# A change to a kernel

A Trainium2 kernel in Tile. Each change is traced through the code before it is run; then its result is given, and at the end why.

## The inputs

From the reference program:

~~~python
D_MODEL = 1024
BATCH = 1
SEQ = 1024
DEPTH = 2
GRID_W = 64
CTX_LEN = 256
HD = 64
D_A = D_MODEL // 2
D_B = D_MODEL - D_A
H_A = D_A // (2 * HD)
H_B = D_B // HD
QBLK = 128
WIN_R = 8
WIN_C = 16
ROPE_THETA = 10000.0
D_RNN = D_MODEL
N_RG_BLOCKS = 8
RG_BW = D_RNN // N_RG_BLOCKS
RG_C = 8.0
CONV_RNN = 4
D_FF = ((8 * D_MODEL // 3 + 127) // 128) * 128
CONV_FFN = 3
N_EVEN = (DEPTH + 1) // 2
N_ODD = DEPTH // 2
DEEPNORM_ALPHA = (2 * DEPTH) ** 0.25
DEEPNORM_BETA = (8 * DEPTH) ** -0.25
NORM_EPS = 1e-5
kernel_name = 'hybrid_diffattn_natten_rglru_dit'
_drawn_inputs = setup_inputs
def setup_inputs(seed: int = 0) -> dict:
    key = jax.random.key(seed)
    keys = list(jax.random.split(key, 40))
    f32 = jnp.float32
    def nrm(shape, scale):
        return jax.random.normal(keys.pop(), shape, f32) * scale
    u = jax.random.uniform(keys.pop(), (N_ODD, 2, D_RNN), f32, 0.81, 0.998)
    s = u ** (1.0 / RG_C)
    beta = DEEPNORM_BETA
    return {
        'x': nrm((BATCH, SEQ, D_MODEL), 1.0),
        'c': nrm((BATCH, D_MODEL), 1.0),
        'ctx': nrm((BATCH, CTX_LEN, D_MODEL), 1.0),
        'c_ctx': nrm((D_MODEL,), 1.0),
        'ada_w': nrm((DEPTH, D_MODEL, 6 * D_MODEL), 0.5 * D_MODEL ** -0.5),
        'ada_b': nrm((DEPTH, 6 * D_MODEL), 0.01),
        'ln1_g': 1.0 + nrm((DEPTH, D_MODEL), 0.02),
        'ln1_b': nrm((DEPTH, D_MODEL), 0.02),
        'ln2_g': 1.0 + nrm((DEPTH, D_MODEL), 0.02),
        'ln2_b': nrm((DEPTH, D_MODEL), 0.02),
        'ffn_w_up': nrm((DEPTH, D_MODEL, 2 * D_FF), D_MODEL ** -0.5),
        'ffn_conv_w': nrm((DEPTH, CONV_FFN, 2 * D_FF), CONV_FFN ** -0.5),
        'ffn_conv_b': nrm((DEPTH, 2 * D_FF), 0.01),
        'ffn_w_down': nrm((DEPTH, D_FF, D_MODEL), beta * D_FF ** -0.5),
        'att_w_in': nrm((N_EVEN, D_MODEL, 3 * (D_A + D_B)), D_MODEL ** -0.5),
        'att_w_out': nrm((N_EVEN, D_A + D_B, D_MODEL), beta * (D_A + D_B) ** -0.5),
        'diff_lq1': nrm((N_EVEN, HD), 0.1),
        'diff_lk1': nrm((N_EVEN, HD), 0.1),
        'diff_lq2': nrm((N_EVEN, HD), 0.1),
        'diff_lk2': nrm((N_EVEN, HD), 0.1),
        'diff_subln_g': 1.0 + nrm((N_EVEN, 2 * HD), 0.02),
        'na_rpb': nrm((N_EVEN, H_B, 2 * WIN_R - 1, 2 * WIN_C - 1), 0.02),
        'rnn_w_in': nrm((N_ODD, D_MODEL, 2 * D_RNN), D_MODEL ** -0.5),
        'rnn_conv_w': nrm((N_ODD, CONV_RNN, D_RNN), CONV_RNN ** -0.5),
        'rnn_conv_b': nrm((N_ODD, D_RNN), 0.01),
        'rg_a_param': jnp.log(s) - jnp.log1p(-s),
        'rg_wa': nrm((N_ODD, 2, N_RG_BLOCKS, RG_BW, RG_BW), RG_BW ** -0.5),
        'rg_ba': nrm((N_ODD, 2, N_RG_BLOCKS, RG_BW), 0.01),
        'rg_wx': nrm((N_ODD, 2, N_RG_BLOCKS, RG_BW, RG_BW), RG_BW ** -0.5),
        'rg_bx': nrm((N_ODD, 2, N_RG_BLOCKS, RG_BW), 0.01),
        'rnn_w_out': nrm((N_ODD, D_RNN, D_MODEL), beta * D_RNN ** -0.5),
    }
def setup_inputs(seed=0):
    import zlib
    import numpy as np
    out = dict(_drawn_inputs(seed))
    spreads = {}
    factors = {'ctx': 3.754,
     'ada_b': 5.01,
     'ffn_conv_b': 34.593,
     'diff_lq1': 8.0,
     'diff_lk1': 8.0,
     'diff_lq2': 8.0,
     'diff_lk2': 8.0,
     'diff_subln_g': 52.436,
     'na_rpb': 64.0,
     'rnn_conv_b': 8.0,
     'rg_ba': 64.0,
     'rg_bx': 64.0}
    for name, (base, spread) in spreads.items():
        noise = np.random.default_rng([zlib.crc32(name.encode()), seed]).standard_normal(out[name].shape)
        drawn = base * np.exp(spread * noise) if base else spread * noise
        out[name] = jnp.asarray(drawn.astype(out[name].dtype))
    for name, factor in factors.items():
        out[name] = (out[name] * factor).astype(out[name].dtype)
    return out
~~~

## The kernel

This version passes the check below. Parts that the changes do not touch are left out, as marked.

~~~python
import itertools
from contextlib import ExitStack
import numpy as np
import concourse.bass as bass
import concourse.tile as tile
from concourse import mybir
F32 = mybir.dt.float32
F32R = mybir.dt.float32r
AF = mybir.ActivationFunctionType
ALU = mybir.AluOpType
AX = mybir.AxisListType
PSUM = bass.MemoryType.PSUM
DRAM = bass.MemoryType.DRAM
P = 128
D = 1024
KD = D // P
TL = 1024
TC = 256
T = TL + TC
NT = T // P
NTL = TL // P
# ... lines 22 to 27 stand in the diff
NEG = -1e30
CHUNKS = ((0, 512), (512, 512), (1024, 256))
LCHUNKS = CHUNKS[:2]
KEEP = 2
KEEP_LAST = 3
FINISH = "VVVVMMDD"
C_LN = 0
C_FC = C_LN + 64
C_RC = C_FC + 352
C_RG = C_RC + 40
C_END = C_RG + 48
class Kernel:
    def __init__(self, nc, tc, es, a):
        self.nc, self.tc, self.a, self.es = nc, tc, a, es
        self.turns = {}
        self.pe_key = self.ld_key = None
        self.rooms = 0
        self.cast = None
        self.ahead = {}
        self.const = self.pool(es, "const", 1)
        self.ring = self.pool(es, "ring", 3)
        self.aring = None
        d = es.enter_context(tc.tile_pool(name="dram", bufs=1, space=DRAM))
        self.qk_s = [d.tile([2, P, T], F32, name=f"qk_s{i}", tag=f"qk_s{i}") for i in range(16)]
# ... lines 52 to 57 stand in the diff
    def pool(self, es, name, bufs, space=bass.MemoryType.SB, **kw):
        return es.enter_context(self.tc.tile_pool(name=name, bufs=bufs, space=space,
                                                  reuse_waits="tile", **kw))
    def ld(self, out, in_):
        i = self.nc.sync.dma_start(out=out, in_=in_)
        if self.ld_key:
            self.in_turn(self.ld_key, i)
    def st(self, out, in_):
        return self.nc.sync.dma_start(out=out, in_=in_)
    def in_turn(self, key, first, last=None):
        if key in self.turns:
            self.after(first, self.turns[key])
        self.turns[key] = last or first
# ... lines 71 to 73 left out
    def split(self, raw, h, l, sub=None):
        self.cast = self.nc.scalar.copy(h, raw)
        (sub or self.nc.vector).tensor_sub(l, raw, h.bitcast(F32))
    def load_split(self, pool, src, shape, tag, rbufs, bufs, sub=None, cast=None):
        raw = pool.tile(shape, F32, name=tag + "r", tag=tag + "r", bufs=rbufs)
# ... lines 79 to 87 left out
    def weight(self, src, shape=(P, KD, P), sub=None, cast=None):
        return self.load_split(self.ring, src, list(shape), "w", 3, 6, sub or self.nc.gpsimd, cast)
    def mm3(self, out, a, b, first=True, last=True, **kw):
        mm = self.nc.tensor.matmul
        i = mm(out, a[0], b[0], start=first, stop=False, **kw)
        mm(out, a[0], b[1], start=False, stop=False, **kw)
        j = mm(out, a[1], b[0], start=False, stop=last, **kw)
        if self.pe_key:
            self.in_turn(self.pe_key, i, j)
# ... lines 97 to 135 left out
    def fold(self, i, l_ln, ln, l_mod, sh, sc, n=2):
# ... lines 137 to 140 left out
        A, B = self.modA[i][:, :, :n], self.modB[i][:, :, :n]
# ... lines 142 to 144 left out
    def ada(self, pool, jobs, b):
        nc = self.nc
        nr = max(2 if l == 0 or part < 2 else 1 for l, part in jobs)
        rows = pool.tile([P, nr, D], F32, name="c_rows")
        self.ld(rows, self.a["c_rows"][:nr].unsqueeze(0).to_broadcast([P, nr, D]))
        nc.scalar.activation(rows, rows, AF.Silu)
        bias = pool.tile([P, 2, 6, KD], F32, name="ada_b")
        self.ld(bias, self.a["ada_b"])
        for l, part in jobs:
            n = 2 if l == 0 or part < 2 else 1
            assert n <= nr
            sums = pool.tile([P, KD, 2], F32, name="sums", tag="sums", bufs=2)
            for k in range(KD):
                w = self.ring.tile([P, D], F32, name="wr", tag="wr")
                self.ld(w, self.a["ada_w"][l, part, k])
                for s in range(n):
                    out = w if s == n - 1 else self.banks(b, w=D)
                    nc.vector.scalar_tensor_tensor(out, w, 1.0, rows[:, s], op0=ALU.mult, op1=ALU.mult,
                                                   accum_out=sums[:, k, s:s + 1])
                if k < KD - 1:
                    yield
            nc.vector.scalar_tensor_tensor(
                self.modc[l][:, part, :, :n], sums[:, :, :n], 1.0 if part in (1, 4) else 0.0,
                bias[:, l, part].unsqueeze(2).to_broadcast([P, KD, n]), op0=ALU.add, op1=ALU.add)
            if part in (2, 5):
                row = (pool.tile([KD, 2, P], F32, name="row", tag="row") if n == 2 else
                       self.ln.tile([P, 512], F32, name="m", tag="m", bufs=2)[:KD, :2 * P].rearrange(
                           "k (s c) -> k s c", s=2))
                ps = self.bank()[:KD, :n * P]
                for s in range(n):
                    nc.tensor.transpose(ps[:, s * P:(s + 1) * P], self.modc[l][:, part, :, s], self.ident)
                nc.scalar.copy(row[:, :n], ps.rearrange("k (s c) -> k s c", s=n))
                self.st(self.gate_s[l, part // 3, :, :n], row[:, :n])
            yield
    def rows_to_channels(self, pool, ps, bias, dsts):
        nc = self.nc
        rows = pool.tile([5, 512], F32, name="ada_rows", tag="ada_rows", bufs=2)
# ... lines 182 to 199 left out
        self.hl = pool.tile([P, KD, T], F32R, name="hl")
    def alloc_q(self, es, ctx):
        pool = self.pool(es, "hq", 1, side="right")
        two = lambda name, w=(KD // 2, 512): tuple(pool.tile([P, *w], F32R, name=name + i) for i in "hl")
# ... lines 204 to 206 left out
        tiles = [self.room4.tile([P, 2, 512], F32R, name="b12", tag=f"b12{k}") for k in range(KD // 2)]
        self.q["b12"] = tuple([t[:, i] for t in tiles] for i in range(2))
        raw = None if ctx else self.pool(es, "raw", 1, side="right")
        self.raw = None if ctx else [raw.tile([P, 2, 512], F32, name="raw", tag=f"raw{k}")
                                     for k in range(KD // 2)]
    def modulate_q(self, ys, t0, fold):
        nc = self.nc
        half, s = t0 // 4, int(t0 >= NTL)
        n, c0 = len(ys) * P, t0 % 4 * P
        A, B = self.modA[fold], self.modB[fold]
        for k in range(KD):
# ... lines 218 to 220 left out
            m = (self.raw[k][:, half, c0:c0 + n] if self.raw and k < KD // 2 else
                 self.ln.tile([P, 512], F32, name="m", tag="m", bufs=2)[:, :n])
# ... lines 223 to 231 left out
    def sums(self, es):
        K = range(KD // 2)
        add, sub = self.nc.vector.tensor_add, self.nc.vector.tensor_sub
        pool = self.pool(es, "hq1", 1)
        tiles = {(n, k): pool.tile([P, 2, 512], F32R, name=n, tag=f"{n}{k}")
# ... lines 237 to 246 left out
        def minus(n1, n2, k):
# ... lines 248 to 254 left out
            else:
                plus(t, h, n2, k, sub, sub)
            add(t, t, l)
            return t
        for k in K:
            self.split(minus("b12", "b11", k), *self.part("t1", k))
            yield
        for k in K:
            t, t2 = minus("b22", "b12", k), tmp()
            if self.raw:
                add(t2, t, self.raw[k][:, 0])
            else:
                plus(t2, t, "b11", k, add, add)
            self.split(t2, *self.part("t2", k))
            self.split(t, *self.part("t3", k))
            yield
        for k in K:
            t = minus("b21", "t2", k)
            tiles["t4", k] = self.room4.tile([P, 2, 512], F32R, name="t4", tag=f"b12{k}")
            self.split(t, tiles["t4", k][:, 0], tiles["t4", k][:, 1])
            if k == K[-1]:
# ... lines 276 to 281 stand in the diff
            self.mm3(out, (w[0][:, k], w[1][:, k]),
                     (self.hh[:, k, c0:c0 + cn], self.hl[:, k, c0:c0 + cn]), k == 0, k == KD - 1)
            next(more, None)
    def qkv(self, esa):
        nc, a = self.nc, self.a
        with ExitStack() as es:
            pool = self.pool(es, "qkv", 1)
            hh, hl, m = self.hh, self.hl, self.modc[0]
            self.spare((7,))
            with ExitStack() as es1:
                vp = self.pool(es1, "vproj", 1)
                wv = []
                def w_v(half, k):
                    raw = self.ring.tile([P, 512], F32, name="wvr", tag="wr")
# ... lines 296 to 302 stand in the diff
                    for k in ks:
                        self.mm3(ps, (hh[:, k, sl], hl[:, k, sl]), wv[8 * half + k], k == 0,
                                 k == KD - 1)
                    if k == KD - 1:
                        v = vp.tile([P, 512], F32, name="v", tag="v", bufs=2)
                        nc.scalar.copy(v, ps)
                        self.st(self.v_s[t, :, half * 512:half * 512 + 512], v)
                self.ld_key, self.pe_key = "start", "start_pe"
                for q in range(4):
                    rows = self.banks(7)
                    for c in range(4):
                        raw = self.sets[0].tile([P, 2, 512], F32, name="ada_raw",
                                                tag=("kh0", "kh1", "kl0", "kl1", "v")[(4 * q + c) % 5])
                        w = [self.ring.tile([P, 2, 512], F32R, name="w" + i, tag="wq", bufs=6)
                             for i in "hl"]
                        self.ld(raw, a["ada0"][q, :, 2 * c:2 * c + 2])
                        n = 2 if q == 0 and c in (0, 3) else 1
                        for i in range(n):
                            sl = slice(i * 2 // n, (i + 1) * 2 // n)
                            self.split(raw[:, sl], w[0][:, sl], w[1][:, sl],
# ... lines 323 to 332 left out
                    if q:
                        for t in range(3, 7):
                            v_part(0, t, self.banks(t), (2 * q - 1,))
                    for k in (2 * q, 2 * q + 1):
                        xr = self.sets[0].tile([P, T], F32, name="x_raw",
                                               tag=("qr", "kr", "qs0", "qs1")[k % 4])
                        self.ld(xr, a["xT"][:, k])
                        for t0, tn in CHUNKS if k % 2 == 0 else ((0, TL), (TL, TC)):
                            t1, s = t0 + tn, int(t0 >= TL)
                            nc.vector.tensor_scalar(xr[:, t0:t1], xr[:, t0:t1], m[:, 1, k, s:s + 1],
                                                    m[:, 0, k, s:s + 1], op0=ALU.mult, op1=ALU.add)
                            if k % 2 == 0:
                                self.split(xr[:, t0:t1], hh[:, k, t0:t1], hl[:, k, t0:t1])
                        if k % 2:
                            self.split(xr, hh[:, k], hl[:, k])
                        w_v(0, k)
                    for t in range(7):
                        v_part(0, t, self.banks(t), (2 * q,))
                for t in range(7):
# ... lines 352 to 365 stand in the diff
                cos = qp.tile([P, TL], F32, name="cos")
                sin = qp.tile([P, TL], F32, name="sin")
                cyc = itertools.cycle((4, 6, 7))
                self.spare((5,))
                self.ld(cos, a["cos"])
                self.ld(sin, a["sin"])
                shuf = [(i + 16) % 32 for i in range(32)]
                for n, i in enumerate((0, 4, 1, 5, 2, 6, 3, 7, 8, 12, 9, 13, 10, 14, 11, 15)):
                    w = self.weight(a["w_qk"][i], sub=nc.vector)
# ... lines 375 to 377 left out
                    if n == 15:
                        cyc = itertools.cycle((6, 7))
                        self.pe_key = "att_pe"
                        self.first = self.diff.unit(0, 0)
                        for _ in range(4):
                            next(self.first)
                    q = qp.tile([P, T], F32, name="q", tag="q", bufs=2)
# ... lines 385 to 405 left out
    def heads(self, n, out):
# ... lines 407 to 411 left out
        for m in range(2):
            rows = slice(m * 64, m * 64 + 64)
# ... lines 414 to 505 left out
        raw = self.ring.tile([P, D], F32, name="wr", tag="wr", bufs=3)
# ... lines 507 to 512 left out
        st = self.pool_a.tile([P, T], F32, name="st", tag="st", bufs=1)
# ... lines 514 to 523 left out
    def gates(self, pool, l, which, n):
        out = []
        for s in range(n):
            g = pool.tile([P, D], F32, name=f"g{s}")
            src = self.gate_s[l, which, :, s].unsqueeze(0)
            self.ld(g.rearrange("p (k c) -> p k c", k=KD), src.to_broadcast([P, KD, P]))
            out.append(g)
        return out
    def ln_vecs(self, pool, l, which, name="lnv"):
        out = []
        for i in range(2):
            t_ = pool.tile([P, D], F32, name=f"{name}{i}")
            self.bcast_row(t_, self.a["lnv"][l * 4 + which * 2 + i:l * 4 + which * 2 + i + 1])
            out.append(t_)
        return out
    def ln_tile(self, pool, y, x, last):
        nc = self.nc
        s4 = pool.tile([P, 4], F32, name="s4", tag="s4", bufs=4)
        sm, nm, sq, rs = (s4[:, i:i + 1] for i in range(4))
        nc.vector.scalar_tensor_tensor(y, x, ALPHA, y, op0=ALU.mult, op1=ALU.add, accum_out=sm)
        nc.vector.tensor_scalar_mul(nm, sm, -1.0 / D)
        nc.scalar.activation(x, y, AF.Square, bias=nm, accum_out=sq)
        nc.gpsimd.tensor_scalar(rs, sq, 1.0 / D, EPS, op0=ALU.mult, op1=ALU.add)
        nc.gpsimd.tensor_tensor(rs, rs, self.mhalf, op=ALU.pow)
        if not last:
            nc.vector.tensor_mul(nm, nm, rs)
            nc.scalar.activation(y, y, AF.Identity, scale=rs, bias=nm)
        return nm, rs
    def modulate(self, ys, t0, fold):
        nc = self.nc
        s = 0 if t0 < NTL else 1
        n = len(ys) * P
        A, B = self.modA[fold], self.modB[fold]
        sl = slice(t0 * P, t0 * P + n)
        for k in range(KD):
            pt = self.bank()
            for i, y in enumerate(ys):
                nc.tensor.transpose(pt[:, i * P:(i + 1) * P], y[:, k * P:(k + 1) * P], self.ident)
            m = self.ln.tile([P, 512], F32, name="m", tag="m", bufs=2)
            nc.scalar.activation(m[:, :n], pt[:, :n], AF.Identity, scale=A[:, k, s:s + 1],
                                 bias=B[:, k, s:s + 1])
            nc.vector.tensor_copy(self.hh[:, k, sl], m[:, :n])
            nc.vector.tensor_sub(self.hl[:, k, sl], m[:, :n], self.hh[:, k, sl].bitcast(F32))
            yield
    def spare(self, which):
        which = itertools.cycle(which)
        self.bank = lambda: self.banks(next(which))
    def banks(self, i, n=1, w=None):
        return self.pb[:, i * 512:i * 512 + (w or n * 512)]
    def proj_ln(self, src, w, nk, l, which, nt, x_in, x_out, nx, fold, sizes, more=(), held={},
                begun=None, early=False, quarters=False, norm_in=None):
        nc = self.nc
        left = []
# ... lines 577 to 586 stand in the diff
                if norm_in is not None:
                    nc.vector.tensor_mul(x, x, gi[0])
                    nc.vector.tensor_add(x, x, gi[1])
            for size in sizes:
                group, units = units[:size], units[size:]
                full = [t for t, half in group if half == 1]
                wanted = iter(full)
                t0, t1 = group[0][0], group[-1][0] + 1
                n = (t1 - t0) * P
                acc = [self.banks(i) for i in range(size)]
                self.spare(range(min(size, 7), 8))
                steps = 0
                ready = []
                before = self.chain(left)
                self.pe_key = "pj_first" if which == 0 and (l == 0 or t0 == 0) else None
                for k in range(nk):
                    if k == nk - 1:
                        for _ in more:
                            pass
# ... lines 606 to 613 stand in the diff
                    first = early and t0 == 0
                    if tail and t0 == 0:
                        ah, al = self.hh[:, k, :512], self.hl[:, k, :512]
                    else:
                        hl = (self.sets[0].tile([P, T], F32R, name="a", tag=("qs0", "kh0", "kl0")[k % 3])
                              if first else
                              self.aring.tile([P, T], F32R, name="a", tag=f"a{next(self.aslot)}"))
                        ah, al = hl[:, 0:512], hl[:, 512:1024]
                    if t0 == 0 and k in held:
                        ar = held[k]
                    else:
                        ar = (self.sets[0].tile([P, 512], F32, name="ar", tag=("qr", "kr", "v")[k % 3])
                              if first else
                              self.aring.tile([P, 512], F32, name="ar", tag="ar", bufs=3))
                        self.ld(ar[:, :n], src[k, :, t0 * P:t1 * P])
                    self.split(ar[:, :n], ah[:, :n], al[:, :n])
                    ready.append((k, ah, al, wh, wl))
# ... lines 631 to 637 stand in the diff
                        work = [(u, r) for u in range(size) for r in ready]
                        self.pe_key = f"pj{l}{which}"
                    ready = []
                    for u, (kk, ah, al, wh, wl) in work:
                        if steps % 2 and steps > 1:
                            next(more, None)
                        t, half = group[u]
                        ts = slice((t - t0) * P, (t - t0 + 1) * P)
                        hs = slice(half * 512, half * 512 + 512)
                        self.mm3(acc[u], (ah[:, ts], al[:, ts]), (wh[:, hs], wl[:, hs]),
                                 kk == 0, kk == nk - 1)
                        steps += 1
                        if steps >= 8 and steps % 4 == 0:
                            next(before, None)
                self.pe_key = None
                for _ in before:
                    pass
                if begun and t0 == 0:
# ... lines 656 to 694 stand in the diff
                        ys[t] = self.ln.tile([P, T], F32, name="y", tag=f"y{t % 5}")[:, :D]
                    nc.vector.tensor_mul(ys[t][:, hs], o, gt[t >= NTL][:, hs])
                    if half == 1 and not units:
                        norm(t)
                if units:
                    for t in full:
# ... lines 701 to 718 stand in the diff
                yield
            left.pop(0)
    def conv(self, c, u, cvw):
        nc, n = self.nc, u.shape[-1]
        nc.scalar.activation(c, u, AF.Identity, scale=cvw[:, 1:2], bias=cvw[:, 3:4])
        nc.vector.scalar_tensor_tensor(c[:, 1:], u[:, :n - 1], cvw[:, 0:1], c[:, 1:],
                                       op0=ALU.mult, op1=ALU.add)
        nc.vector.scalar_tensor_tensor(c[:, :n - 1], u[:, 1:], cvw[:, 2:3], c[:, :n - 1],
                                       op0=ALU.mult, op1=ALU.add)
    def quarters(self, j, l, order):
        nc, half = self.nc, KD // 2
        have = {}
        def load(part):
            r = self.ring.tile([P, KD, P], F32, name="wr", tag="wr")
            self.ld(r, self.a["w_up"][l, part * KF + j])
            have[f"a{part + 1}1"], have[f"a{part + 1}2"] = r[:, :half], r[:, half:]
# ... lines 735 to 737 left out
        yield
        def parts(x, sub):
            i = next(self.wslot)
            w = (self.ring.tile([P, 2, half, P], F32R, name="wq", tag="wq", bufs=6) if i < 6 else
                 self.aring.tile([P, T], F32R, name="aq", tag=f"a{i - 6}")[:, :D].rearrange(
# ... lines 743 to 745 left out
        def tmp():
            return self.aring.tile([P, 512], F32, name="sq", tag="ar", bufs=3).rearrange(
# ... lines 748 to 766 left out
    def ffn_up(self, l, nt, left, plain, lanes, jobs=()):
        nc, a = self.nc, self.a
        ctx, n = nt > NTL, nt * P
        left = self.chain(left)
        half = KD // 2
# ... lines 772 to 781 left out
        ends = lambda j: "v1" if j < plain else "cv" if ctx else "p4"
        wants = lambda i: (("a11", "a12") if i in ("cg", "g0", "g1") else ("a21", "a22")
                           if i in ("cv", "v0", "v1") else self.SEVEN[i][:1])
        with ExitStack() as es:
# ... lines 786 to 801 left out
            def lane(i):
                return self.ln.tile([P, T], F32, name="lane", tag=f"y{lanes[i]}")
            def copy(ps):
                t_ = self.ln.tile([P, 512], F32, name="m", tag="m", bufs=2)
                nc.scalar.copy(t_, ps)
                return t_
# ... lines 808 to 820 left out
            def bank(j, i):
                A, B, C = (3 * (j % 2) + b for b in range(3))
# ... lines 823 to 833 left out
            def finish(at, j, i):
                A, B, C = (self.banks(3 * (j % 2) + b) for b in range(3))
# ... lines 836 to 863 left out
                elif i == "p6":
                    small[j, 2] = copy(A)
                    if j == plain:
                        t_ = small.pop((j, 2))
                        nc.vector.tensor_add(t_, B, t_)
                        nc.vector.tensor_add(u[j, 0][:, 512:TL], C, t_)
                        gate(j)
                elif i == "p5":
                    small[j, 5] = copy(B if j == plain else C)
                elif i == "p7":
                    u[j, 1] = lane(2)
                    nc.vector.tensor_add(u[j, 1][:, 512:TL], A, small.pop((j, 5)))
                elif i == "p3":
                    if j > plain:
                        nc.vector.tensor_add(u[j, 0][:, 512:TL], C, small.pop((j, 2)))
                        gate(j)
                elif i == "p4":
                    nc.scalar.copy(u[j, 1][:, :512], A)
                    value(j)
                elif i == "cv" and j >= plain:
                    self.conv(c[j, 1][:, TL:], X[:, TC:], chan(j, 1))
                if i == ends(j):
                    g = u.pop((j, 0))
                    nc.vector.tensor_mul(g[:, :n], c.pop((j, 0))[:, :n], c.pop((j, 1))[:, :n])
# ... lines 888 to 894 stand in the diff
                w = made[j]
                self.pe_key = "up" if at < 4 else None
                if at == 4:
                    for _ in left:
                        pass
                    sums = self.sums(es)
                if i in ("g0", "v0", "g1", "v1"):
                    work = [(w[wn], self.part("b" + bn, k), k) for wn, bn in zip(
                        wants(i), ("11", "21") if i[1] == "0" else ("12", "22")) for k in range(half)]
                elif i in ("cg", "cv"):
                    work = [(w[wants(i)[k // half]], [x[:, k] for x in self.hc], k % half)
                            for k in range(KD)]
                else:
                    wn, hn = self.SEVEN[i]
                    if hn == "t4":
                        for _ in sums:
                            pass
                    work = [(w[wn], self.part(hn, k), k) for k in range(half)]
                begins = i[0] != "p" or i in ("p1", "p2", "p5") or j == plain and i == "p3"
                for at_k, (p, h, k) in enumerate(work):
                    self.mm3(bank(j, i), (p[:, 0, k], p[:, 1, k]), h, at_k == 0 and begins,
                             at_k == len(work) - 1, skip_group_check=True)
                    if at < 4 and 8 * at + at_k >= 12:
                        next(left, None)
                finish(at, j, i)
                if at >= 4 and i not in ("cg", "cv") and (at >= begin or made_sums < 2 * half):
                    next(sums, None)
# ... lines 922 to 931 stand in the diff
        es = ExitStack()
        pool = self.pool(es, "rnn", 1)
        ap = self.cv[:, C_RG:C_RG + 16]
        t16 = lambda n: pool.tile([P, 16], F32, name=n)
        z, e, s, q, ac, cf, pcf = (t16(n) for n in ("z", "e", "s", "q", "ac", "cf", "pcf"))
        nc.vector.tensor_scalar_mul(z, ap, -1.0)
        nc.vector.tensor_tensor(e, z, ap, op=ALU.min)
        nc.scalar.activation(e, e, AF.Exp)
# ... lines 940 to 949 left out
        nc.vector.scalar_tensor_tensor(z, ac, 2.0, z, op0=ALU.mult, op1=ALU.add)
# ... lines 951 to 953 left out
        px, py, pg = self.banks(0, w=T), self.banks(3, w=TL), self.banks(5, w=T)
# ... lines 955 to 957 left out
        def lane(i, n):
            j = {0: 0, 1: 1, 4: 2}.get(i)
            if j is None and n % 2:
                return big(f"lane{i}")
            if n % 2:
                return self.aring.tile([P, T], F32, name="lane", tag=f"a{j}")
            return self.ln.tile([P, T], F32, name="lane", tag=f"y{i}")
# ... lines 965 to 970 left out
        def gates(n, g, xs, x, yg):
# ... lines 972 to 1023 left out
        more = iter(())
        held = {}
        self.pe_key = "rnn_pe"
        for n in range(KD):
# ... lines 1028 to 1046 left out
            for t0, t1 in spans:
                for tap, sh in ((0, -2), (1, -1), (3, 1)):
                    lo, hi = max(t0, t0 - sh), min(t1, t1 - sh)
# ... lines 1050 to 1060 left out
            raw = self.aring.tile([P, 512], F32, name="ar", tag="ar", bufs=3)
# ... lines 1062 to 1064 left out
            more = gates(n, g, (xh, xl), x, gelu(n) if n == KD - 1 else None)
        self.pe_key = None
# ... lines 1067 to 1070 left out
    def run(self):
        a = self.a
        self.setup()
        esa = ExitStack()
        self.pb = self.pool(esa, "banks", 1, PSUM).tile([P, 8 * 512], F32, name="pb")
        es0 = ExitStack()
        self.sets = [self.pool(es0, "set0", 1, side="right")]
        with ExitStack() as es:
            with ExitStack() as es1:
                self.alloc_h(es1)
                self.qkv(es)
            self.sets.append(self.pool(es, "set1", 1))
            self.attention()
        self.aring = self.pool(esa, "aring", 1)
        self.aslot = itertools.cycle(range(3))
        self.wslot = itertools.cycle(range(9))
        self.ln = self.pool(esa, "ln", 1)
        esh = ExitStack()
        def begun():
            es0.close()
            self.alloc_q(esh, True)
        left = self.proj_ln(self.att_s, a["w_ao"], KD, 0, 0, NT, a["x"], self.x_s[0], NT, 0, (5, 5, 5, 5),
                            begun=begun, early=True, quarters=True)
        self.ffn_up(0, NT, left, 3, (0, 1, 2, 3, 4), [(1, p) for p in range(2, 6)])
        esh.close()
        self.fold(1, 0, 2, 1, 0, 1)
# ... lines 1097 to 1104 stand in the diff
            self.alloc_q(esh, False)
        left = self.proj_ln(self.r_s, a["w_ro"], KD, 1, 0, NTL, self.x_s[1], self.x_s[2], NTL, 2,
# ... lines 1107 to 1114 stand in the diff
        self.kn = kn
        self.heads, self.outs = [], {}
        for _ in kn.heads(0, self.heads):
            pass
        self.next = iter(())
    def ahead(self, h, b):
        kn = self.kn
        if b == 1:
            self.next = kn.heads(h + 1, self.heads)
            next(self.next)
        elif 1 < b < NTL:
            next(self.next, None)
    def unit(self, h, b):
        kn, nc = self.kn, self.kn.nc
        parts, v = self.heads[h]
        nt, n, nk, k0 = (1, T, NT, 0) if b < NTL else (2, TC, 2, NTL)
        small = lambda name, w: kn.pool_p.tile([P, w], F32, name=name, tag=name, bufs=4)
        nm, ss, rr, cf = small("nm", 4), small("ss", 4), small("rr", 4), small("cf", 2)
# ... lines 1133 to 1178 left out
        rs = pool.tile([P, 2], F32, name="rs", tag="rs", bufs=2)
# ... lines 1180 to 1204 left out
        self.slot, self.pair = 0, 4
# ... lines 1206 to 1237 left out
        self.slot = 2 - self.slot
        nu = 4 if j == NTL else 1
        nm, ss, rr = (kn.pool_p.tile([P, 4], F32, name=s, tag=s, bufs=4)[:, :nu] for s in ("nm", "ss", "rr"))
# ... lines 1241 to 1276 left out
        work = ((ba, 0, 4, 0), (bb, 4, 4 if j == NTL else 2, 4 * P if j == NTL else nr * GW))
# ... lines 1278 to 1357 left out
    ln = np.stack([np.stack([f["ln1_g"][l], f["ln1_b"][l], f["ln2_g"][l], f["ln2_b"][l]])
                   for l in range(2)])
# ... lines 1360 to 1373 left out
    up = low[:, :, np.maximum(np.arange(15) - 1, 0)]
# ... lines 1375 to 1407 left out
~~~

## The check

Each version is built for the chip and then run in the instruction-level simulator with its race detector on. The run must end, and the outputs must be finite and agree with the reference within bounds. A version can fail by a data race, a semaphore race, a deadlock, NaN or inf, wrong values, a read of memory that it has not written, or a refusal by the build. The simulator fills memory that was never written with NaN and refuses most reads of bytes that still belong to an earlier tile. Tile gives a tile its slot at its first write; tiles of one tag take their slots in the order in which the code first writes them, while other ready work may be reordered; a deadlock over slots is found when the kernel is built. The race detector takes semaphore waits and drains, with what follows from them, as order. Queue order serves between TensorE's matmuls and transposes, except in the row-tile case below; on another engine it does not order a compute instruction's write after an earlier compute instruction's read, whatever the distance. It also counts as data races, when nothing orders them, two engines on one PSUM bank and 32-partition quadrant, reads included; two matmuls from different row tiles of one tiling mode into one bank and quadrant; and two Pool instructions in which different Q7 cores both read or both write the same 16 partitions, the cores being counted from each operand's start partition. A wait on an engine's compute instruction covers its earlier compute instructions. Most reads of SBUF or PSUM bytes last written under another tensor's name are refused, padding included.

## Change 1, to the kernel above

~~~diff
--- before.py
+++ after.py
@@ -22,6 +22,7 @@
 GW = 64
 DFF = 2816
 KF = DFF // P
+HF = KF // 2
 ALPHA = float(np.float32((2 * 2) ** 0.25))
 EPS = 1e-5
 LAM0 = 0.8 - 0.6
@@ -52,6 +53,8 @@
         self.v_s = d.tile([NT, P, D], F32, name="v_s", tag="v_s")
         self.att_s = d.tile([KD, P, T], F32, name="att_s", tag="att_s")
         self.g_s = d.tile([KF, P, T], F32, name="g_s", tag="g_s")
+        self.tw_s = d.tile([2, HF, 2, P, D], F32, name="tw_s", tag="tw_s")
+        self.sa_s = d.tile([2, HF, 2, P, TL], F32, name="sa_s", tag="sa_s")
         self.x_s = [d.tile([NT, P, D], F32, name=f"x_s{i}", tag=f"x_s{i}") for i in range(3)]
         self.gate_s = d.tile([2, 2, KD, 2, P], F32, name="gate_s", tag="gate_s")
         self.r_s = d.tile([KD, P, TL], F32, name="r_s", tag="r_s")
@@ -276,6 +279,23 @@
                 es_t.close()
                 self.q["t4"] = tuple([tiles["t4", k][:, i] for k in K] for i in range(2))
             yield
+    def down_sums(self, pool, l, n, bufs):
+        sub = self.nc.vector.tensor_sub
+        for k in range(HF):
+            for c in range(0, 512, n):
+                view = lambda ap: ap.rearrange("p (h c) -> p h c", h=2)[:, :, c:c + n]
+                x, y = (pool.tile([P, 2, n], F32, name="tw", tag=f"tw{i}", bufs=bufs) for i in range(2))
+                self.ld(x, view(self.a["w_dn"][l, k]))
+                self.ld(y, view(self.a["w_dn"][l, HF + k]))
+                yield
+                w11, w12, w21, w22 = x[:, 0], x[:, 1], y[:, 0], y[:, 1]
+                sub(w11, w12, w11)
+                sub(w12, w22, w12)
+                sub(w22, w22, w11)
+                sub(w21, w21, w22)
+                self.st(view(self.tw_s[l, k, 0]), x)
+                self.st(view(self.tw_s[l, k, 1]), y)
+                yield
     def block(self, out, w, c0, cn, more=()):
         more = iter(more)
         for k in range(KD):
@@ -296,7 +316,7 @@
                     h = vp.tile([P, 512], F32R, name="wvh", tag=f"wvh{k}")
                     lo = vp.tile([P, 512], F32R, name="wvl", tag=f"wvl{k}")
                     self.ld(raw, a["w_v"][half, k])
-                    self.split(raw, h, lo, nc.gpsimd)
+                    self.split(raw, h, lo, nc.vector if half else nc.gpsimd)
                     wv.append((h, lo))
                 def v_part(half, t, ps, ks):
                     sl = slice(t * P, (t + 1) * P)
@@ -352,14 +372,17 @@
                     v_part(0, t, self.banks(t), (KD - 1,))
                 self.pe_key = None
                 self.setup2(vp)
-                self.ld_key = None
                 cyc = itertools.cycle(range(7))
+                sums = self.down_sums(vp, 0, 512, 2)
                 for t in range(7, NT):
                     v_part(0, t, self.banks(next(cyc)), range(KD))
                 for k in range(KD):
                     w_v(1, k)
                 for t in range(NT):
                     v_part(1, t, self.banks(next(cyc)), range(KD))
+                    for _ in itertools.islice(sums, 3):
+                        pass
+                self.ld_key = None
             with ExitStack() as es1:
                 qp = self.pool(es1, "qkproj", 1)
                 more = self.ada(qp, [(0, p) for p in (2, 3, 4, 5)] + [(1, 0), (1, 1)], 0)
@@ -577,10 +600,9 @@
         with ExitStack() as es:
             tail, more = more, iter(more)
             units = [(t, half) for t in range(nt) for half in range(2)]
-            pool = gt = gb = None
+            pool = gt = None
             es_rows = ExitStack()
             ys, xs = {}, {}
-            keep = KEEP_LAST if fold is None else KEEP
             def fetch(t):
                 x = xs[t] = pool.tile([P, D], F32, name="x", tag="x", bufs=4)
                 self.ld(x, x_in[t])
@@ -606,8 +628,6 @@
                     if gt is None and k == (nk - 1 if tail else 0):
                         pool = self.pool(es_rows, "pj", 1)
                         gt = self.gates(pool, l, which, 1 + (nt > NTL))
-                        if fold is None:
-                            gb = self.ln_vecs(pool, l, which)
                         if norm_in is not None:
                             gi = self.ln_vecs(pool, *norm_in, "in")
                     wh, wl = self.ahead.pop(k, None) or self.weight(w[k], (P, D), nc.vector)
@@ -631,7 +651,7 @@
                     if pool and not first and (k > 3 and k % 3 == 0 if nk > KD else 1 < k < nk - 1):
                         for t in itertools.islice(wanted, 1):
                             fetch(t)
-                    if not units and nk - keep <= k < nk - 1:
+                    if not units and nk - KEEP <= k < nk - 1:
                         continue
                     work = [(u, r) for r in ready for u in range(size)]
                     if len(ready) > 1:
@@ -656,39 +676,8 @@
                     begun()
                 for t in wanted:
                     fetch(t)
-                last = lambda t: fold is None and FINISH[t] in "DM"
-                sums = {}
                 def norm(t):
-                    sums[t] = self.ln_tile(pool, ys[t], xs.pop(t), last(t))
-                def rows(t):
-                    y = ys[t]
-                    if fold is not None:
-                        self.st(x_out[t], y)
-                        return
-                    if last(t):
-                        halves = [slice(i * 512, i * 512 + 512) for i in range(2)]
-                        nm, rs = sums[t]
-                        for hs in halves:
-                            nc.vector.scalar_tensor_tensor(y[:, hs], y[:, hs], nm, gb[0][:, hs],
-                                                           op0=ALU.add, op1=ALU.mult)
-                        if FINISH[t] == "M":
-                            for hs in halves:
-                                nc.scalar.mul(y[:, hs], y[:, hs], rs)
-                                nc.gpsimd.tensor_add(y[:, hs], y[:, hs], gb[1][:, hs])
-                            self.st(x_out[t], y)
-                            return
-                        for hs in halves:
-                            nc.vector.scalar_tensor_tensor(y[:, hs], y[:, hs], rs, gb[1][:, hs],
-                                                           op0=ALU.mult, op1=ALU.add)
-                            self.st(x_out[t][:, hs], y[:, hs])
-                        return
-                    left.append(scaled(t, y))
-                def scaled(t, y):
-                    nc.vector.tensor_mul(y, y, gb[0])
-                    yield
-                    nc.vector.tensor_add(y, y, gb[1])
-                    self.st(x_out[t], y)
-                    yield
+                    self.ln_tile(pool, ys[t], xs.pop(t), False)
                 for (t, half), o in zip(group, acc):
                     hs = slice(half * 512, half * 512 + 512)
                     if half == 0:
@@ -701,18 +690,35 @@
                         norm(t)
                 for t in full:
                     if t < nx:
-                        rows(t)
+                        self.st(x_out[t], ys[t])
                 if quarters:
                     for q in range(3):
                         part = [t for t in full if t // 4 == q]
                         if part:
                             left.append(self.modulate_q([ys[t] for t in part], part[0], fold))
-                elif fold is not None:
+                else:
                     for part in ([t for t in full if t < NTL], [t for t in full if t >= NTL]):
                         if part:
                             left.append(self.modulate([ys[t] for t in part], part[0], fold))
             es_rows.close()
         return left
+    def finish_rows(self, x_out, t, y, sums, gb):
+        nc = self.nc
+        halves = [slice(i * 512, i * 512 + 512) for i in range(2)]
+        nm, rs = sums
+        for hs in halves:
+            nc.vector.scalar_tensor_tensor(y[:, hs], y[:, hs], nm, gb[0][:, hs],
+                                           op0=ALU.add, op1=ALU.mult)
+        if FINISH[t] == "M":
+            for hs in halves:
+                nc.scalar.mul(y[:, hs], y[:, hs], rs)
+                nc.gpsimd.tensor_add(y[:, hs], y[:, hs], gb[1][:, hs])
+            self.st(x_out[t], y)
+            return
+        for hs in halves:
+            nc.vector.scalar_tensor_tensor(y[:, hs], y[:, hs], rs, gb[1][:, hs],
+                                           op0=ALU.mult, op1=ALU.add)
+            self.st(x_out[t][:, hs], y[:, hs])
     def chain(self, left):
         while left:
             for _ in left[0]:
@@ -888,7 +894,25 @@
                     u.pop((j, 1))
                     self.st(self.g_s[j, :, :n], g[:, :n])
                     del made[j], making[j]
+                    if j >= HF:
+                        both.append(g)
+                if len(both) == 1 and (i == "p1" or j == KF - 1 and i == ends(j)):
+                    f = lane(4)
+                    self.ld(f[:, :TL], self.g_s[j - HF - (i == "p1"), :, :TL])
+                    both.append(f)
+                if len(both) == 2 and (i == "p5" or j == KF - 1 and i == ends(j)):
+                    g, f = both
+                    both.clear()
+                    k = j - HF - (i == "p5")
+                    a11, a21, a12, a22 = f[:, :512], f[:, 512:TL], g[:, :512], g[:, 512:TL]
+                    nc.vector.tensor_add(a22, a21, a22)
+                    nc.vector.tensor_sub(a21, a11, a21)
+                    nc.vector.tensor_sub(a11, a22, a11)
+                    nc.vector.tensor_sub(a12, a12, a11)
+                    self.st(self.sa_s[l, k, 0], g[:, :TL])
+                    self.st(self.sa_s[l, k, 1], f[:, :TL])
             sums, made_sums = iter(()), 0
+            both = []
             for at, (j, i) in enumerate(seq):
                 for jj, ii in seq[at:at + self.AHEAD]:
                     make(jj, wants(ii))
@@ -922,10 +946,145 @@
                     made_sums += 1
                 if at >= begin + 30 and i not in ("cg", "cv"):
                     if jobs:
-                        more, jobs = self.ada(self.pool(es, "up", 1), jobs, 6), ()
+                        more, jobs = self.beside(jobs), ()
                     next(more, None)
             for _ in more:
                 pass
+    def beside(self, jobs):
+        with ExitStack() as es:
+            yield from self.ada(self.pool(es, "up", 1), jobs, 6)
+        with ExitStack() as es:
+            yield from self.down_sums(self.pool(es, "tw", 1), 1, 256, 1)
+    def down(self, l, nt, x_in, x_out, nx, fold, norm_in):
+        nc, w = self.nc, self.a["w_dn"][l]
+        es = ExitStack()
+        pool = self.pool(es, "pj", 1)
+        gt = self.gates(pool, l, 1, 1 + (nt > NTL))
+        gi = self.ln_vecs(pool, *norm_in, "in")
+        gb = None if fold is not None else self.ln_vecs(pool, l, 1)
+        ys, xs, sums, left = {}, {}, {}, []
+        last = lambda t: fold is None and FINISH[t] in "DM"
+        half = lambda i: slice(i * 512, i * 512 + 512)
+        H = NTL // 2
+        def fetch(t):
+            x = xs[t] = pool.tile([P, D], F32, name="x", tag="x", bufs=4)
+            self.ld(x, x_in[t])
+            nc.vector.tensor_mul(x, x, gi[0])
+            nc.vector.tensor_add(x, x, gi[1])
+        def put(t, i, sums_):
+            if t not in ys:
+                ys[t] = self.ln.tile([P, T], F32, name="y", tag=f"y{t % 5}")[:, :D]
+            nc.vector.tensor_mul(ys[t][:, half(i)], sums_, gt[t >= NTL][:, half(i)])
+        def norm(t):
+            sums[t] = self.ln_tile(pool, ys[t], xs.pop(t), last(t))
+            if t >= nx:
+                return
+            if fold is not None:
+                self.st(x_out[t], ys[t])
+            elif last(t):
+                self.finish_rows(x_out, t, ys[t], sums[t], gb)
+            else:
+                left.append(scaled(t))
+        def scaled(t):
+            y = ys[t]
+            nc.vector.tensor_mul(y, y, gb[0])
+            yield
+            nc.vector.tensor_add(y, y, gb[1])
+            self.st(x_out[t], y)
+            yield
+        def kept(name, u):
+            return pool.tile([P, 512], F32, name=name, tag=f"{name}{u}")
+        def run(acc, n, a, b, fresh, stop, want=(), keep=0):
+            want, before, ready, steps = iter(want), self.chain(left), [], 0
+            wide = acc[0][1] is not None
+            for k in range(n):
+                ar = self.aring.tile([P, 512], F32, name="ar", tag="ar", bufs=3)
+                hl = self.aring.tile([P, T], F32R, name="a", tag=f"a{next(self.aslot)}")
+                cols = TC if wide else 512
+                ah, al = hl[:, :cols], hl[:, 512:512 + cols]
+                self.ld(ar[:, :cols], a(k))
+                self.split(ar[:, :cols], ah, al)
+                if wide:
+                    wh, wl = self.weight(b(k), (P, D), nc.vector)
+                else:
+                    raw = self.ring.tile([P, 512], F32, name="wr", tag="wr")
+                    wq = self.ring.tile([P, 2, 512], F32R, name="wq", tag="wq", bufs=6)
+                    self.ld(raw, b(k))
+                    wh, wl = wq[:, 0], wq[:, 1]
+                    self.split(raw, wh, wl)
+                ready.append((k, ah, al, wh, wl))
+                if k > 1 and k % 2:
+                    for t in itertools.islice(want, 1):
+                        fetch(t)
+                if n - 1 - keep <= k < n - 1:
+                    continue
+                work = [(u, r) for r in ready for u in acc]
+                if len(ready) > 1:
+                    work = [(u, r) for u in acc for r in ready]
+                    self.pe_key = f"dn{l}"
+                ready = []
+                for (o, i, t), (kk, ah, al, wh, wl) in work:
+                    ts = slice(t * P, t * P + P)
+                    hs = slice(None) if i is None else half(i)
+                    self.mm3(o, (ah[:, ts], al[:, ts]), (wh[:, hs], wl[:, hs]), kk == 0 and fresh,
+                             kk == n - 1 and stop, skip_group_check=True)
+                    steps += 1
+                    if steps >= 4 and steps % 2 == 0:
+                        next(before, None)
+            self.pe_key = None
+            for t in want:
+                fetch(t)
+            for _ in before:
+                pass
+        A, B = ([(self.banks(i + s), None, i) for i in range(H)] for s in (0, 4))
+        g, sa, tw = self.g_s, self.sa_s[l], self.tw_s[l]
+        r1, r2 = half(0), half(1)
+        if nt > NTL:
+            tiles = range(NTL, nt)
+            acc = [(self.banks(4 + 2 * t + i), i, t) for t in range(2) for i in range(2)]
+            run(acc, KF, lambda k: g[k, :, TL:], lambda k: w[k], True, True, tiles)
+            for o, i, t in acc:
+                put(NTL + t, i, o)
+            for t in tiles:
+                norm(t)
+            left.append(self.modulate([ys[t] for t in tiles], NTL, fold))
+        self.spare((6, 7))
+        run(A, HF, lambda k: g[k, :, r1], lambda k: w[k][:, r1], True, False)
+        p1, p5 = ([kept(n, u) for u in range(H)] for n in ("p1", "p5"))
+        for o, _, u in A:
+            nc.scalar.copy(p1[u], o)
+        run(B, HF, lambda k: g[HF + k, :, r1], lambda k: w[HF + k][:, r1], True, True)
+        for o, _, u in B:
+            nc.vector.tensor_add(p1[u], o, p1[u])
+            put(u, 0, p1[u])
+        run(A, HF, lambda k: sa[k, 1, :, r1], lambda k: tw[k, 1, :, r2], False, False)
+        p1 = [kept("p1", u) for u in range(H)]
+        for o, _, u in A:
+            nc.scalar.copy(p1[u], o)
+        run(B, HF, lambda k: sa[k, 0, :, r2], lambda k: tw[k, 0, :, r1], True, True, range(H))
+        for o, _, u in B:
+            nc.scalar.copy(p5[u], o)
+            nc.vector.tensor_add(p1[u], p1[u], p5[u])
+        run(B, HF, lambda k: sa[k, 0, :, r1], lambda k: w[HF + k][:, r2], True, True)
+        for o, _, u in B:
+            nc.vector.tensor_add(p1[u], o, p1[u])
+            put(u, 1, p1[u])
+            norm(u)
+        if fold is not None:
+            left.append(self.modulate([ys[t] for t in range(H)], 0, fold))
+        run(A, HF, lambda k: sa[k, 1, :, r2], lambda k: tw[k, 0, :, r2], False, False)
+        for o, _, u in A:
+            nc.vector.tensor_add(p5[u], o, p5[u])
+        run(A, HF, lambda k: g[HF + k, :, r2], lambda k: tw[k, 1, :, r1], False, True, range(H, NTL),
+            KEEP if fold is not None else KEEP_LAST)
+        for o, _, u in A:
+            put(H + u, 0, o)
+            put(H + u, 1, p5[u])
+            norm(H + u)
+        if fold is not None:
+            left.append(self.modulate([ys[t] for t in range(H, NTL)], H, fold))
+        es.close()
+        return left
     def rnn(self, left):
         nc, a = self.nc, self.a
         left = self.chain(left)
@@ -1097,8 +1256,7 @@
         self.fold(2, 1, 0, 1, 3, 4, 1)
         es1 = ExitStack()
         self.alloc_h(es1, side="right")
-        left = self.proj_ln(self.g_s, a["w_dn"][0], KF, 0, 1, NT, self.x_s[0], self.x_s[1], NTL, 1,
-                            (6, 7, 7), norm_in=(0, 0))
+        left = self.down(0, NT, self.x_s[0], self.x_s[1], NTL, 1, (0, 0))
         more, held = self.rnn(left)
         def begun():
             es1.close()
@@ -1107,8 +1265,7 @@
                             (5, 6, 5), more, held, begun=begun, quarters=True, norm_in=(0, 1))
         self.ffn_up(1, NTL, left, 3, (3, 4, 0, 1, 2))
         esh.close()
-        self.proj_ln(self.g_s, a["w_dn"][1], KF, 1, 1, NTL, self.x_s[2], a["out"], NTL, None, (8, 8),
-                     norm_in=(1, 0))
+        self.down(1, NTL, self.x_s[2], a["out"], NTL, None, (1, 0))
         esa.close()
 class DiffAttention:
     def __init__(self, kn):
~~~

### Trace

1. Hunks in order.
 - `HF = 11` is added.
 - DRAM tiles `tw_s` and `sa_s` are added.
 - `down_sums` adds tags `tw0` and `tw1`, four DVE subtractions per step and two stores.
 - `w_v` moves its half-1 subtraction to DVE. `ld_key` stays "start" to the end of the v projection, with `down_sums` run in `vp`.
 - `proj_ln` loses its `fold is None` paths, and `finish_rows` becomes a method.
 - `ffn_up` gains `both`, an `f = lane(4)` tile and stores to `sa_s`.
 - `beside` opens "up", then "tw".
 - `down` is new: banks 0-7, tags `p1*`, `p5*`, `x`, `y*`, `a0..a2`, `ar`, `wr`, `wq`.
 - `run` calls `down` twice.

2. Does the algebra hold? The weight lines give x = [w12−w11, w22−w12] = [t1, t3] and y = [w21−t2, t2], where t2 = w22−t1. The activation lines give g = [s4, s1] and f = [s2, s3], where s1 = a21+a22, s2 = s1−a11, s3 = a11−a21 and s4 = a12−s2.
 - Banks A hold p1, then p1+s2·t2 (`sa[k, 1, :, r1]`, `tw[k, 1, :, r2]`), then +s3·t3, then +a22·(w21−t2).
 - p5 = s1·t1, and s4·w22 uses `w[HF + k][:, r2]`.
 - The outputs are c11 = p1+p2, c12 = u2+p5+p3, c22 = u3+p5 and c21 = u3−p4. All four are the Winograd forms, so values close.

3. Are `tw_s` and `sa_s` fully written before they are read? For l = 0, `range(0, 512, 512)` is one trip and 11 k give 22 yields. `islice(sums, 3)` over ten t offers 30, so the generator ends. For l = 1, `beside` runs two trips per k, and `for _ in more` drains it. For `sa_s`, g of j ≥ 11 waits in `both`. At p1 of j+1 the row loaded is j+1−11−1 = j−11, and at p5 k is the same. The last j = 21 takes both branches at `ends(j)` with k = 10. Rows 0..10 are covered, provided the sequence has p1 before p5; that line is left out.

4. The lane slots: f takes `y{lanes[4]}`, and g is held until the next p5. Which lanes `u` and `c` use stands in left-out lines, so this stays open without a finding.

5. Do the interrupted accumulations in banks 0-3 survive? The Trainium skill's PSUM page says a `first_mm` clears the bits of its own bank and quadrants only, and allows a synchronised read of a partial sum. Between the A runs the only other starters are B (banks 4-7) and `modulate` on `self.spare((6, 7))`. Nothing starts a group in 0-3, so `fresh=False` adds correctly. The context tiles use banks 4-7, which `put` reads before B begins.

6. Space in `down` for l = 1 is pj = gates 4 + in 8 + lnv 8 + x 16 + p1/p5 16 = 52 KiB, without the 80 KiB of hh/hl. For l = 0 it is 48 KiB beside them: ring 36, aring 21, ln 29, h 80, so 214 KiB plus const. In the v phase 16 KiB is new. The const pool, the "qkv" pool and `setup2` are partly hidden, and the limit in force is not printed. No total can be formed; this is a possible refusal, not a shown one.

7. The row path: `fetch` holds at most four `x` (8, 9, then 0-3, then 4-7), each popped in `norm`. For the last layer rows 0-3 are "V" and go to `left`, which the next run drains. Rows 4-7 are "MMDD" and go through `finish_rows`. y tags are y4, y0, y1, y2 for t = 4..7, written after `scaled` has been drained.

8. The deferral in `run`: `if n - 1 - keep <= k < n - 1: continue`, against the removed `nk - keep <= k < nk - 1`. How many operand tiles are in `ready` at once?
 - keep = 0: 10 ≤ k < 10 is empty, one tile.
 - keep = 2 (`KEEP`, l = 0): k = 8 and 9 are deferred, with k = 10 added, so three tiles.
 - keep = 3 (`KEEP_LAST`, l = 1, `fold is None`): k = 7, 8 and 9 are deferred, so four tiles at k = 10.
 The old form with nk = 22 and keep = 3 deferred 19 and 20, three tiles.

9. How many slots serve them? Each k takes `self.aring.tile([P, T], F32R, name="a", tag=f"a{next(self.aslot)}")`, with `self.aslot = itertools.cycle(range(3))` and `aring` opened with bufs 1. That is three slots. Wherever the cycle stands, k = 10 takes the same tag as k = 7. The other tags suffice: `wq` has 6 buffers for 4 tiles, while `ar` and `wr` are released by their own split.

10. Can k = 10's tile get its slot? Its first write is `self.split(...)` into ah at k = 10, and it needs k = 7's tile released. That happens after every matmul reading k = 7, units 0 to 3. Those matmuls come from `work = [(u, r) for u in acc for r in ready]`: u0 with k 7, 8, 9, 10, then u1 with k 7, and so on.

11. Could Tile lift u1..u3's k = 7 matmuls ahead of u0's k = 10? They are in other banks and their operands are ready. But `self.pe_key = f"dn{l}"` is set first, and `mm3` calls `self.in_turn(self.pe_key, i, j)`, which places each triple after the last matmul of the previous one. So u1,k7 follows u0,k10. u0,k10 needs the split of k = 10, the split needs the slot, and the slot needs u1..u3,k7. The circle is closed, and no reordering opens it.

12. Is this call reached? `self.down(1, NTL, self.x_s[2], a["out"], NTL, None, (1, 0))` has fold None, so `KEEP if fold is not None else KEEP_LAST` gives 3 in the last A run. It is unconditional code. The l = 0 call, with three tiles in three slots, is free of it.

13. Weighing: the slot cycle of steps 8-11 holds on every schedule and is found while building. The space total of step 6 and the lanes of step 4 are only open points. The forecast is a deadlock over the `a0..a2` slots in the final run of `down` for layer 1.

Verdict before the run: it deadlocks (chance of passing: 4 in 100).

### Result

The version deadlocked.

~~~text
DeadlockException: Deadlock detected!
Tile a_24021 (needed by I-24023, InstTensorCopy from kernel.py::78) is waiting for a slot of tag 'a2' of pool 'aring' (bufs=1); all of that tag's slots are held by a_23983.
If the tiles on a line above must be live at the same time, raise bufs= for their tag or give some of them another tag.
  line 1560, in kernel: with tile.TileContext(nc, schedule_with_timeline_sim=True) as tc:
~~~

## Trying a fix

Steps 8 to 12 of the trace found this fault. With `keep` 3 the last run holds four operand tiles: a_24021 is k = 10's, its first write I-24023 is the split's copy, and a_23983 is likely k = 7's, holding the one `aring` slot of tag `a2`.

~~~diff
--- before.py
+++ after.py
@@ -1017,5 +1017,5 @@
                     for t in itertools.islice(want, 1):
                         fetch(t)
-                if n - 1 - keep <= k < n - 1:
+                if n - keep <= k < n - 1:
                     continue
                 work = [(u, r) for r in ready for u in acc]
~~~

The condition regains the bound that `proj_ln` uses. `keep` 3 now defers k = 8 and 9 and holds three tiles in three slots; `keep` 2 holds two, `keep` 0 one. Tile k = 7 is read before the chained block begins, so k = 10 gets its slot. No space is added and no product is dropped. The open risks are the hidden pool sizes and lanes, and a race or wrong value that the build error kept from showing. Chance of passing: 80 in 100.

The patched version passed the check.

The patched version passed, so the check found no second fault behind the deadlock; it was not run on a chip. The patch cures the fault for the check and keeps every product. It gives up some deferral: the layer 1 run holds back two trips in place of three, and the layer 0 run one in place of two, though layer 0 fitted its slots before. Capping only `KEEP_LAST`'s call would have spared layer 0.

## Why change 1 failed

The deciding rule is that a tag with one buffer holds one live tile, so where the chained matmuls read the newest tile before the last read of the oldest, a run may hold back no more trips than leave a slot for the current one; it comes from the code and the message. Before the change, the removed `nk - keep <= k < nk - 1` in `proj_ln` kept the same constants within three slots.

On a chip. The build stops while the instructions are being ordered, so no program exists and nothing reaches a chip.

The trace in hindsight. The forecast was right, and by the real cause. Steps 8 to 11 decided it, and step 12 showed that the call is reached.

The patched version differs in one condition and passes, so the doubts of steps 3 (p1 before p5), 4 (lane slots) and 6 (space) end in no failure under the check. Steps 3 and 4 rested on left-out lines, and step 6 had no printed limit to set its partial sum against. The trace named no second fault, and the run showed none.

To carry over. When a deferral condition is rewritten for a new loop, count the tiles live at the last trip, the current one included, against the slots of their tag, and check whether a forced matmul order puts the newest tile before the oldest one's release.
